# A change to a kernel

A Trainium2 kernel in raw Bass. Each change is traced through the code before it is run; then its result is given, and at the end why.

## The inputs

From the reference program:

~~~python
D_MODEL = 1024
BATCH = 1
SEQ = 512
DEPTH = 2
CHUNK = 64
LN_EPS = 1e-5
GMLP_HEADS = 4
GMLP_WIDTH = D_MODEL
GMLP_HEAD_DIM = GMLP_WIDTH // GMLP_HEADS
GMLP_BLOCK = 128
POOL_WINDOWS = (2, 4, 8, 16)
POOL_GROUPS = len(POOL_WINDOWS)
POOL_WIDTH = D_MODEL
POOL_GROUP_DIM = POOL_WIDTH // POOL_GROUPS
EVEN_IN = 3 * GMLP_WIDTH + 2 * POOL_WIDTH
EVEN_MIX = GMLP_WIDTH + POOL_WIDTH
MLA_HEADS = 16
MLA_NOPE = 128
MLA_ROPE = 64
MLA_V = 128
MLA_Q_RANK = 256
MLA_KV_RANK = 128
MLA_WIDTH = MLA_HEADS * MLA_V
ODD_IN = MLA_Q_RANK + MLA_KV_RANK + MLA_ROPE + MLA_WIDTH
ROPE_THETA = 10000.0
Q_BLOCK = 128
ATTN_SCALE = (MLA_NOPE + MLA_ROPE) ** -0.5
DEEPNORM_ALPHA = (2.0 * DEPTH) ** 0.25
DEEPNORM_BETA = (8.0 * DEPTH) ** -0.25
N_EVEN = (DEPTH + 1) // 2
N_ODD = DEPTH // 2
D_MIX = D_MODEL
D_RET = D_MIX // 2
D_SB = D_MIX - D_RET
RET_HEADS = 4
RET_HEAD_DIM = D_RET // RET_HEADS
SB_HEADS = 8
SB_HEAD_DIM = D_SB // SB_HEADS
ROPE_BASE = 10000.0
EPS = 1e-6
ADA_SCALE = 0.2
def setup_inputs(seed=0):
    out = dict(first_inputs(seed))
    for name, value in second_inputs(seed + 1).items():
        if name != "x":
            out[name + "_2"] = value
    return out
def setup_inputs(seed=0):
    import zlib
    import numpy as np
    out = dict(_drawn_inputs(seed))
    spreads = {}
    factors = {'ada_b': 8.0,
     'gmlp_norm_g': 8.0,
     'gmlp_norm_b': 8.0,
     'gmlp_bs': 8.0,
     'pool_b': 8.0,
     'pool_scale': 4.383,
     'mla_q_norm_g': 8.0,
     'mla_kv_norm_g': 8.0,
     'norm_g_2': 8.0,
     'b_ada_2': 3.576,
     'final_g_2': 2.809}
    for name, (base, spread) in spreads.items():
        noise = np.random.default_rng([zlib.crc32(name.encode()), seed]).standard_normal(out[name].shape)
        drawn = base * np.exp(spread * noise) if base else spread * noise
        out[name] = __import__('jax').numpy.asarray(drawn.astype(out[name].dtype))
    for name, factor in factors.items():
        out[name] = (out[name] * factor).astype(out[name].dtype)
    return out
~~~

## The kernel

This version passes the check below. Parts that the changes do not touch are left out, as marked.

~~~python
import itertools
from contextlib import ExitStack
import numpy as np
import concourse.bass as bass
from concourse import mybir
F32 = mybir.dt.float32
F32R = mybir.dt.float32r
I32 = mybir.dt.int32
ALU = mybir.AluOpType
ACT = mybir.ActivationFunctionType
AX = mybir.AxisListType
P = 128
D = 1024
S = 512
NB = S // P
DC = D // P
DEPTH = 4
HD = 256
GH = 4
# ... lines 20 to 27 left out
TILE = 2048
HEAD_COLS = 1280
QUARTER = 512
SEC = 8
# ... lines 32 to 48 left out
NCOL = _n
MAT = {}
_m = 0
for _name, _k in (("ident", P), ("ones", P), ("center", P), ("strict", P), ("edge", 4 * PAD)):
# ... lines 53 to 60 stand in the diff
REDUX_BEHIND = {19: GROUPS[2]}
PIECES_WITH = {}
_n = 2 * SEC
for _T in (*range(4, 37), *range(46, 53), *range(64, 70)):
# ... lines 65 to 67 left out
def plan_steps():
# ... lines 69 to 101 left out
    def stat(width, eps, mean, lhs, count_bank, banks, half=None, border=None):
# ... lines 103 to 114 left out
    def border(l, last):
        ln, both = l < 3, l == 2
# ... lines 117 to 122 left out
        def column_sums(half):
            d = stat(D, 0 if ln else 1, ln, "sums" if ln else "squares", 7, (6, 5) if ln else (6,), half, l)
            return d, stat(D, 1, False, "derived", 7, (4,), half, l) if both else None
# ... lines 126 to 130 left out
        for part in ("by_gain", "by_bias", "sq_gain", "sum2", "sum1") if both else ("sum2", "sum1"):
            to = at + 1 if both or l > 2 or at else 4
            out_half(1, at, to)
            columns_of(0, part)
            at = to
# ... lines 136 to 141 left out
        if both:
# ... lines 143 to 158 left out
        left = dict(s=s["stat"], rho=both and rho["stat"])
# ... lines 160 to 170 left out
        right = dict(s=s["stat"], rho=both and rho["stat"])
# ... lines 172 to 174 left out
        if both:
            steps.append(dict(op="fours", l=l, items=range(2, 3)))
            steps.append(dict(op="stat_bcast", **rho))
        if l < 4:
            steps.append(dict(op="fours", l=l, items=range(3 if both else 2, ITEMS)))
        blocks(2)
        steps[-1].update(right)
    for T in range(FIRST):
        st["T"] += 1
    steps.append(dict(op="opening"))
    first_values = [chunk("V", FIRST - 2, h=0, c=b) for b in range(NB)]
    del steps[-NB:]
    first_u = [chunk("U", FIRST - 1, n=n, sub=n) for n in range(2)]
# ... lines 188 to 238 left out
    for n in range(DC):
        if n > 0:
            T = begin()
        last = chunk("OUT0", T, n=n, l=0, tmp=False, halves=n == DC - 1)
# ... lines 243 to 282 left out
    for n in range(DC):
        T = begin()
        last = chunk("OUT1", T, n=n, l=1, tmp=False, halves=n == DC - 1)
        after_tile(T)
    border(2, [last])
    for l in (2, 3):
        base = 8 * (l - 2)
        norm = None
        for u in range(8):
# ... lines 292 to 301 left out
            for sub, kind in enumerate(("AQ", "AK")):
# ... lines 303 to 353 left out
        for i in range(4):
            if i > 0:
                T = begin()
            last = [chunk("OUT%d" % l, T, n=2 * i + sub, l=l, sub=sub, tmp=False, halves=i == 3) for sub in range(2)]
# ... lines 358 to 360 left out
def build(nc, wt, adat, colst, matst, rmatst, xt, pos, wst, bst, poolt, decayt, rot, out):
    steps, totals, tile_done, tmp_owner, redux_chunk, head_tile, spare_tiles = plan_steps()
    NT = totals["T"]
    wb, before_in, landed, last_tile = [], [], [], {}
    for T in range(NT):
        if T == FIRST - 1:
            kind = 5
        elif T in spare_tiles:
            kind = 2 + spare_tiles.index(T)
        else:
            kind = sum(t not in spare_tiles and t != FIRST - 1 for t in range(T)) % 2
        wb.append(kind)
        before_in.append(last_tile.get(kind, -1))
        arrives = 0 if T < FIRST else 32 if T < FIRST + 2 else 16
# ... lines 375 to 377 left out
    with ExitStack() as ctx:
        def sem(name):
            return ctx.enter_context(nc.semaphore(name))
        at = [(nc.sbuf_base + 31) // 32 * 32]
        def place(name, shape, dt, offset=None):
            n = 4 * int(np.prod(shape[1:]))
            n = (n + 31) // 32 * 32
            if offset is None:
                offset = at[0]
                at[0] += n
            return nc.alloc_sbuf_tensor_at(name, shape, dt, offset=offset)
        cols = place("cols", [P, NCOL], F32)
        mats = place("mats", [P, NMAT], F32)
# ... lines 391 to 394 left out
        cond = place("cond", [P, 16], F32)
# ... lines 396 to 428 left out
        w_raw = [place(f"w_raw{i}", [P, TILE], F32) for i in range(2)]
        w_hi = [place(f"w_hi{i}", [P, TILE], F32R) for i in range(2)]
        w_lo = [place(f"w_lo{i}", [P, TILE], F32R) for i in range(2)]
        ada_at = at[0]
        ada_raw = place("ada_raw", [P, 2, D], F32)
        acc = place("acc", [P, 2, D], F32)
# ... lines 435 to 439 left out
        tmp = place("tmp", [P, 4, S], F32)
        s_at = at[0]
        sum1 = place("sum1", [P, S], F32)
        sum2 = place("sum2", [P, S], F32)
# ... lines 444 to 451 stand in the diff
        mixa_hi = place("mixa_hi", [P, DC, S], F32R, area + 24 * KB)
        mixa_lo = place("mixa_lo", [P, DC, S], F32R, area + 40 * KB)
        poolw = place("poolw", [P, 4, 2, HD], F32, area + 56 * KB)
        ws = place("ws", [P, GH, P], F32, area + 64 * KB)
        bs = place("bs", [P, GH, P], F32, area + 66 * KB)
        rb = place("rb", [P, DC, P], F32, area + 68 * KB)
        padded = place("padded", [P, 4, PAD + S], F32, area + 64 * KB)
        rmats_raw = place("rmats_raw", [P, 4 * P], F32, area + 64 * KB + 4 * 4 * (PAD + S))
        mixb_hi = place("mixb_hi", [P, DC, S], F32R, h_at)
        mixb_lo = place("mixb_lo", [P, DC, S], F32R, h_at + 16 * KB)
        sz = place("sz", [P, MH, S], F32, area)
        mixc_lo = place("mixc_lo", [P, MH, S], F32R, area)
        mixc_hi = place("mixc_hi", [P, MH, S], F32R, h_at)
        b = area + 32 * KB
# ... lines 466 to 477 left out
        own, spare = wb[head_tile], wb[head_tile + 1]
        tail = [w_at[i] + 4 * HEAD_COLS for i in range(6)]
        p_even = [place(f"p_even{i}", [P, (i + 1) * P], F32, o)
                  for i, o in enumerate((tail[4 + own] + 12 * P, tail[2 + own] + 16 * P, tail[4 + own], tail[2 + own]))]
        p_odd = [place(f"p_odd{i}", [P, (i + 1) * P], F32, tmp_at + 4 * P * i * (i + 1) // 2) for i in range(NB)]
        q_rot = [[place(f"q_rot{i}{e}", [P, S], F32R, o) for e, o in enumerate(at2)]
                 for i, at2 in enumerate(((b + 30 * KB, b + 32 * KB), (tail[2 + spare], tmp_at + 4 * P * 10)))]
        v_tok = [place(f"v_tok{i}", [P, 2, 2 * P], F32, o) for i, o in enumerate((b + 12 * KB, tail[4 + spare]))]
# ... lines 486 to 494 left out
        by_gain = place("by_gain", [P, S], F32, area + 32 * KB)
        by_bias = place("by_bias", [P, S], F32, area + 34 * KB)
        sq_gain = place("sq_gain", [P, S], F32, area + 36 * KB)
        sq_part = place("sq_part", [P, S], F32, area + 38 * KB)
        decay = place("decay", [P, RH, S], F32, area)
        rot_c = place("rot_c", [P, S], F32, area + 8 * KB)
        rot_s = place("rot_s", [P, S], F32, area + 10 * KB)
        b = area + 12 * KB
# ... lines 503 to 524 left out
        for i, o in enumerate((area, area + 50 * KB, area + 50 * KB)):
            w_raw.append(place(f"spare_raw{i}", [P, TILE], F32, o))
            w_hi.append(place(f"spare_hi{i}", [P, TILE], F32R, o + 8 * KB))
            w_lo.append(place(f"spare_lo{i}", [P, TILE], F32R, o + 16 * KB))
        w_raw.append(place("first_raw", [P, TILE], F32, area + 40 * KB))
        w_hi.append(place("first_hi", [P, TILE], F32R, area + 48 * KB))
        w_lo.append(place("first_lo", [P, TILE], F32R, area + 56 * KB))
        bank = ctx.enter_context(nc.psum_tensor("bank", [P, 8, S], F32))
        ident = mats[:, MAT["ident"]:MAT["ident"] + P]
        ones = mats[:, MAT["ones"]:MAT["ones"] + P]
        center = mats[:, MAT["center"]:MAT["center"] + P]
        strict = mats[:, MAT["strict"]:MAT["strict"] + P]
        floors = rmats[:].rearrange("p a b -> p (a b)").bitcast(F32)
        def col(name, i=0, n=1):
            return cols[:, COL[name] + i:COL[name] + i + n]
        def f(t):
# ... lines 541 to 547 stand in the diff
        decay_in = sem("decay_in")
        w_landed = [sem(f"w_landed{i}") for i in range(5)]
        w_hi_done = sem("w_hi_done")
        w_lo_done = sem("w_lo_done")
# ... lines 552 to 559 stand in the diff
        open_acc = sem("open_acc")
        early_used = sem("early_used")
        ada_done = sem("ada_done")
        cond_done = sem("cond_done")
# ... lines 564 to 575 left out
        first_full = sem("first_full")
# ... lines 577 to 665 left out
        Z_AT = {(e, i): (t, c0) for t, tile in enumerate(Z_TILES) for e, i, c0 in tile}
# ... lines 667 to 673 left out
            def link(ins, behind=0):
                count[0] += 1
                ins.then_inc(in_order[name], 1)
                if count[0] > behind:
                    eng.wait_ge(in_order[name], count[0] - behind)
# ... lines 679 to 693 left out
        def pieces_summed(q):
            return q - 2 * SEC
        def split_count(T):
            return T + 1 - FIRST
        def k_slot(k):
            return wb[k // 4], slice(512 * (k % 4), 512 * (k % 4) + 512)
        piece_at = {}
        for units in GROUPS:
            for i in range(SEC * len(units)):
                piece_at[SEC * units[0] + i] = units, i
        ada_in = {}
        for q in range(2 * SEC, SEC * UNITS):
# ... lines 706 to 751 left out
        RET_INDEX = {d["stat"]: i for i, d in enumerate(d for d in stats if d["lhs"] == "ret2")}
# ... lines 753 to 763 left out
        FOURS = {d["C"]: kinds[i:i + 4] for i, d in enumerate(kinds) if (d["kind"], d.get("n", d.get("u"))) in
                 (("QC", 0), ("AQ", 0))}
        IN_FOURS = {C + i for C in FOURS for i in range(4)}
        BORDER_FOUR = dict(zip((1, 2, 3), FOURS.values()))
# ... lines 768 to 777 left out
        LAST_IN_HALVES = [d for d in kinds if d.get("halves")]
        HALF_COUNT = {d["C"]: i + 1 for i, d in enumerate(LAST_IN_HALVES)}
        CHUNK_BANK, RIGHT_BANK, BEFORE_IN_BANK, last_in = {}, {}, {}, {}
        for d in kinds:
# ... lines 782 to 796 left out
            if d.get("halves"):
# ... lines 798 to 814 left out
        before = None
# ... lines 816 to 820 left out
                before = d["post"]
            if d["op"] == "chunk":
                key = (d["kind"], d.get("l", 0), d.get("n", d.get("u", d.get("h"))), d.get("c", 0))
                post_of[key] = d["post"]
# ... lines 825 to 851 stand in the diff
                both = w_raw[wb[T]][:].rearrange("p (k d) -> p k d", k=4)
                for h in range(2):
                    src = wt[2 + h, :, D * part:D * part + D].rearrange("p (k d) -> p k d", k=4)
                    sp.dma_start(both[:, :, HD * h:HD * h + HD], src).then_inc(w_landed[wb[T]], 16)
            load_values(0)
            sp.dma_start(ws[:], wst).then_inc(layer0_in, 16)
            sp.dma_start(bs[:], bst).then_inc(layer0_in, 16)
            sp.dma_start(rmats_raw[:], rmatst).then_inc(rmats_in, 16)
            load_values(1)
            def load(T):
                if before_in[T] >= 0:
                    sp.wait_ge(w_lo_done, split_count(before_in[T]))
                if 2 <= before_in[T] - head_tile <= MH // 2:
                    sp.wait_ge(uv_lo_done, before_in[T] - head_tile - 1)
                if T == spare_tiles[0]:
                    sp.wait_ge(mixb_lo_done, DC)
                    sp.wait_ge(chunk_full, Y_CHUNK[3] + 1)
                elif T == spare_tiles[1]:
                    sp.wait_ge(pv_full, MH)
                elif T == spare_tiles[2]:
                    sp.wait_ge(ro_full, RH)
                n = cols_of[T]
                sp.dma_start(w_raw[wb[T]][:, 0:n], wt[T, :, 0:n]).then_inc(w_landed[wb[T]], 16)
            def pieces(T):
                for q in PIECES_WITH.get(T, ()):
# ... lines 877 to 883 stand in the diff
                    rows = slice(n * (i % w), n * (i % w) + n)
                    for e, u in enumerate(units):
                        sp.dma_start(ada_raw[n * e:n * e + n, q % 2, :],
                                     adat[SEC * u + i // w, rows, :]).then_inc(ada_landed[q % 2], 16)
            for T in range(NT):
                if T + 1 in spare_tiles:
                    load(T + 1)
                if T >= FIRST + 2 and T not in spare_tiles:
                    load(T)
                if T not in spare_tiles:
                    if T - 1 in spare_tiles:
                        pieces(T - 2)
                    pieces(T - 1)
                if T == FIRST + 2:
                    sp.wait_ge(chunk_full, U_CHUNK[1] + 1)
                    sp.dma_start(poolw[:], poolt).then_inc(pool_in, 16)
                if T == spare_tiles[0]:
                    sp.dma_start(posi[:], pos.partition_broadcast(P)).then_inc(layer0_in, 16)
                if T == head_tile + MH // 2 + DC + 1:
                    wait_tile_done(sp, T - 2)
                    sp.dma_start(decay[:], decayt).then_inc(decay_in, 16)
                    sp.dma_start(rot_c[:], rot[0]).then_inc(decay_in, 16)
                    sp.dma_start(rot_s[:], rot[1]).then_inc(decay_in, 16)
            for half, tok in enumerate(HALVES):
                for n in range(DC):
                    sp.wait_ge(fin_done, DC * half + n + 1)
                    sp.dma_start(out[:, n, tok], outf[:, n, tok]).then_inc(out_done, 16)
            sp.wait_ge(out_done, 32 * DC)
        @block.tensor
        def _(pe):
            def mm3(dst, ah, al, bh, bl, start, stop):
                pe.matmul(dst, ah, bl, start=start, stop=False, skip_group_check=True)
                pe.matmul(dst, al, bh, start=False, stop=False, skip_group_check=True)
                return pe.matmul(dst, ah, bh, start=False, stop=stop, skip_group_check=True)
            def keep_busy(n):
                for i in range(n):
                    pe.matmul(bank[:, 5, 0:NCOL - 1], cols[:, 0:P], cols[:, 0:NCOL - 1], start=True, stop=True)
            h_seen = [0]
            def wait_h(l, k):
                if 8 * l + k + 1 > h_seen[0]:
                    h_seen[0] = 8 * l + k + 1
# ... lines 925 to 950 stand in the diff
                              k == 0, k == DC - 1)
                    if k == DC - 1:
                        ins.then_inc(chunk_full, 1)
                if k == 3:
                    ins.then_inc(early_used, 1)
            def open_u(k):
                bf = wb[FIRST - 1]
                pe.wait_ge(open_lo, 2 * k + 2)
                for n in range(2):
                    a = k * HD + n * P
                    ins = mm3(bank[:, 4 + n, :], w_hi[bf][:, a:a + P], w_lo[bf][:, a:a + P], h_hi[:, k, :],
                              h_lo[:, k, :], k == 0, k == DC - 1)
                    if k == DC - 1:
# ... lines 964 to 979 stand in the diff
                                  stop=True).then_inc(rows_full, 1)
                h_seen[0] = DC
            def values(d):
                for v in d["of"]:
# ... lines 984 to 989 left out
                    for j in range(4):
                        k, w = 4 * d["part"] + j, slice(512 * j, 512 * j + 512)
                        ins = mm3(bank[:, bk, :], h_hi[:, k, blk], h_lo[:, k, blk], w_hi[wb[d["T"]]][:, w],
                                  w_lo[wb[d["T"]]][:, w], k == 0, k == DC - 1)
                    if d["part"] == 1:
                        ins.then_inc(chunk_full, 1)
            def fours(l, items):
# ... lines 997 to 1003 left out
                def product(d, k, tok, start, stop):
                    T, a = d["T"], k * HD + d["sub"] * P
                    return mm3(bank[:, CHUNK_BANK[d["C"]], tok], w_hi[wb[T]][:, a:a + P], w_lo[wb[T]][:, a:a + P],
# ... lines 1007 to 1027 left out
            def out_half(d):
                tok = HALVES[d["half"]]
                for c, k in d["pairs"]:
# ... lines 1031 to 1041 left out
                    a = k * P if l < 2 else order[k] * HD + c["sub"] * P
                    f_in = k if l == 1 else order[k] % DC
                    dst = bank[:, (RIGHT_BANK if d["half"] else CHUNK_BANK)[C], tok]
                    ins = mm3(dst, w_hi[wb[T]][:, a:a + P], w_lo[wb[T]][:, a:a + P], rh[:, f_in, tok],
# ... lines 1046 to 1048 left out
            def columns_of(d):
# ... lines 1050 to 1056 left out
                src = {"by_gain": by_gain, "by_bias": by_bias, "sq_gain": sq_gain, "sum2": sum2, "sum1": sum1}[part]
                to = {"sum2": 0, "sum1": 1 if border < 3 else 0, "by_gain": 2, "by_bias": 3, "sq_gain": 4}[part]
# ... lines 1059 to 1061 left out
                for b in (2 * half, 2 * half + 1):
                    pe.matmul(bank[:, 7, NB * to + b:NB * to + b + 1], src[:, b * P:(b + 1) * P], ones[:, 0:1],
                              start=first and b == 0, stop=False, skip_group_check=True)
            def last_sums(l, half):
# ... lines 1066 to 1068 left out
                weights = gain_cols[:, 0:n] if l == 1 else ones[:, 0:1]
# ... lines 1070 to 1073 left out
                for b in blocks:
                    pe.matmul(bank[:, 7, NB + b:NB * (n + 1):NB], x[:, DC - 1, b * P:(b + 1) * P], weights,
                              start=False, stop=True, skip_group_check=True)
                pe.wait_ge(last_sq, squares_counted(l, half))
                for b in blocks:
                    o = bank[:, 7, b:NB * 5:NB * 4] if l == 1 else bank[:, 7, b:b + 1]
                    ins = pe.matmul(o, sqr[:, b * P:(b + 1) * P], weights[:, 0:2] if l == 1 else weights, start=False,
                                    stop=True, skip_group_check=True)
                return ins
            def out_chunk(d, ks):
                kind, T = d["kind"], d["T"]
                for k in ks:
# ... lines 1086 to 1097 left out
                    ins = mm3(bank[:, CHUNK_BANK[d["C"]], :], w_hi[wb[T]][:, w], w_lo[wb[T]][:, w], rh, rl,
                              k == 0, k == 2 * DC - 1)
                return ins
            def out_part(d):
                T, C = d["T"], d["C"]
                for i in d["part"]:
# ... lines 1104 to 1109 left out
                    for c in range(2):
                        a = k * HD + c * P
                        ins = mm3(bank[:, (C + c) % 2, :], w_hi[wb[T]][:, a:a + P], w_lo[wb[T]][:, a:a + P],
# ... lines 1113 to 1115 left out
            def chunk(d, late=False, early=False):
                kind, T, C = d["kind"], d["T"], d["C"]
                between = kind == "AQ" and d["u"] == 1
                if C in IN_FOURS or d.get("halves"):
# ... lines 1120 to 1128 left out
                if kind == "redux":
                    n = len(d["units"])
                    pe.wait_ge(quarter_done, 1)
                    pe.wait_ge(ada_done, pieces_summed(SEC * (d["units"][-1] + 1)))
                    for j in range(DC):
                        ins = pe.matmul(dst[:, n * j:n * j + n], acc[:, d["group"] % 2, j * P:(j + 1) * P],
# ... lines 1135 to 1156 left out
                else:
                    order = MIX_ORDER if kind in ("OUT2", "OUT3") else range(DC)
                    for i, k in enumerate(order):
# ... lines 1160 to 1168 left out
                        a = k * HD + d["sub"] * P
                        ins = mm3(dst, w_hi[wb[T]][:, a:a + P], w_lo[wb[T]][:, a:a + P],
# ... lines 1171 to 1173 left out
            def head_qr(j):
# ... lines 1175 to 1182 left out
                for k in range(2):
                    w = slice(k * 384 + 2 * P, k * 384 + 3 * P)
                    ins = mm3(bank[:, 5, :], w_hi[wb[T]][:, w], w_lo[wb[T]][:, w],
                              qc_hi[:, k, :], qc_lo[:, k, :], k == 0, k == 1)
                ins.then_inc(qr_full, 1)
            def head_q(t):
# ... lines 1189 to 1192 left out
                for k in range(2):
                    w = slice(k * 384 + e * P, k * 384 + (e + 1) * P)
                    ins = mm3(bank[:, 7, :], w_hi[wb[T]][:, w], w_lo[wb[T]][:, w],
# ... lines 1196 to 1217 left out
            def head_scores(t, i):
# ... lines 1219 to 1230 left out
                pe.matmul(bank[:, bk, c], rot[:, q], kr_hi[:, 0:n], start=False, stop=True,
                          skip_group_check=True).then_inc(sc_full, 1)
# ... lines 1233 to 1260 left out
            def pair_scores(l, u, g):
                pe.wait_ge(post_done, post_of["AK", l, u, 0])
                for t, tile in enumerate(Z_TILES):
# ... lines 1264 to 1267 left out
                    for e, i, c0 in tile:
                        n, q = (i + 1) * P, slice(i * P, (i + 1) * P)
                        o = bank[:, Z_BANKS[u][t], c0:c0 + n]
                        pe.matmul(o, q_dup[:, e, q], k_both[:, e, 0:n], start=c0 == 0, stop=False,
                                  skip_group_check=True)
                        ins = pe.matmul(o, q_low[:, e, q], k_both[:, e, 0:n], start=False, stop=True,
                                        skip_group_check=True)
                    ins.then_inc(z_full, 1)
            for d in steps:
# ... lines 1277 to 1292 left out
                elif op == "gain_sums":
                    pe.wait_ge(gain_part_done, 1)
                    pe.matmul(bank[:, 7, 0:3], ones, gain_part[:], start=True, stop=True).then_inc(gain_full, 1)
# ... lines 1296 to 1316 left out
                elif op == "stat_cols":
# ... lines 1318 to 1324 left out
                    elif lhs == "squares":
                        pe.wait_ge(last_sq, squares_counted(d["border"] - 1, d["half"]))
                        for b in (2 * d["half"], 2 * d["half"] + 1):
                            ins = pe.matmul(bank[:, 7, b:b + 1], sqr[:, blocks[b]], column, start=False, stop=True,
                                            skip_group_check=True)
                    else:
# ... lines 1331 to 1337 left out
                        src = {"q2": kv_sq[:, 0, :], "kv2": kv_sq[:, 1, :], "ret2": ret_sq[:]}[lhs]
# ... lines 1339 to 1414 left out
                elif op == "att_mid":
                    u, l = d["u"], d["l"]
                    if u < SP_PAIRS:
                        s = SP_PAIRS * (l - 2) + u
                        pe.wait_ge(a_done, 5 * (s + 1))
                        for t, tile in enumerate(A_TILES):
# ... lines 1421 to 1438 left out
                elif op == "att_out":
                    u, l = d["u"], d["l"]
                    if u < SP_PAIRS:
                        s = SP_PAIRS * (l - 2) + u
                        pe.wait_ge(post_done, post_of["VT", l, u, 0])
                        for t, tile in enumerate(A_TILES):
                            pe.wait_ge(a_lo_done, 5 * s + t + 1)
                            for e, J, c0 in tile:
                                w = slice(c0, c0 + (NB - J) * P)
                                o = bank[:, 2 + e, J * P:S]
                                pe.matmul(o, av_both[:, J, e, :], sp_lo[:, t, w], start=(e, J) in ((0, 0), (1, 2)),
                                          stop=False, skip_group_check=True)
                                ins = pe.matmul(o, av_both[:, J, e, :], sp_hi[:, t, w], start=False,
                                                stop=(e, J) in ((0, 2), (1, 0)), skip_group_check=True)
                        ins.then_inc(ao_full, 1)
        @block.scalar
        def _(act):
            link = chain(act, "act")
            def split_tile(T):
                n = early_columns(T)
                act.wait_ge(w_landed[wb[T]], landed[T])
# ... lines 1460 to 1466 left out
                act.activation(w_hi[wb[T]][:, 0:n], w_raw[wb[T]][:, 0:n], ACT.Copy).then_inc(w_hi_done, 1)
            def split_late(T, c):
                act.wait_ge(v_full, 2 * (T - head_tile - 1))
                act.activation(w_hi[wb[T]][:, c], w_raw[wb[T]][:, c], ACT.Copy).then_inc(uv_hi_done, 1)
# ... lines 1471 to 1514 left out
            def split_heads(d):
                kind, src = d["kind"], bank[:, CHUNK_BANK[d["C"]], :]
                if kind == "VT":
                    wait_unit_out(act, d["g"] - 1)
                    ins = act.activation(av_high, src.rearrange("p (b e r) -> p b e r", b=NB, e=2), ACT.Copy)
                else:
                    wait_unit_scores(act, d["g"] - 1)
                    for e in range(2):
                        own, other = slice(64 * e, 64 * e + 64), slice(64 - 64 * e, P - 64 * e)
                        if kind == "AK":
                            ins = act.activation(k_both[own, e, :], src[own, :], ACT.Copy)
                        else:
                            act.activation(q_dup[own, e, :], src[own, :], ACT.Copy, scale=0.125)
                            ins = act.activation(q_dup[other, e, :], src[own, :], ACT.Copy, scale=0.125)
                ins.then_inc(chunk_taken, 1)
            def chunk(d):
# ... lines 1531 to 1547 left out
                src = bank[:, CHUNK_BANK[C], :]
                func, scale, bias = ACT.Copy, 1.0, 0.0
                if kind == "redux":
# ... lines 1551 to 1553 left out
                    dst, src = red[:, g % 2, 0:n], src[:, 0:n]
# ... lines 1555 to 1579 left out
                    func, dst = ACT.Silu, ag[:, g % 2, :]
                act.activation(dst, src, func, scale=scale, bias=bias).then_inc(chunk_taken, 1)
            def opening():
                act.wait_ge(cols_in, 16)
# ... lines 1584 to 1590 stand in the diff
                    act.activation(w_hi[bf][:, w], w_raw[bf][:, w], ACT.Copy).then_inc(open_hi, 1)
                    bk, shift, scale = 7 - k % 2, h_shift[:, 0, k:k + 1], h_scale[:, 0, k:k + 1]
# ... lines 1593 to 1599 stand in the diff
                        act.wait_ge(h_lo_done, k - 1)
                    act.activation(tmp[:, 2 + k % 2, :], x[:, k, :], ACT.Identity, scale=scale,
                                   bias=shift).then_inc(h_v_done, 1)
                act.wait_ge(early_used, 1)
                act.wait_ge(w_landed[wb[FIRST]], landed[FIRST])
                act.activation(w_hi[wb[FIRST]][:], w_raw[wb[FIRST]][:], ACT.Copy).then_inc(w_hi_done, 1)
# ... lines 1606 to 1779 left out
        def _(dve):
            link = chain(dve, "dve")
            def split_tile(T):
                n = early_columns(T)
                dve.wait_ge(w_hi_done, split_count(T))
                dve.tensor_tensor(w_lo[wb[T]][:, 0:n], w_raw[wb[T]][:, 0:n], f(w_hi[wb[T]][:, 0:n]),
                                  ALU.subtract).then_inc(w_lo_done, 1)
            def split_late(T, c):
                dve.wait_ge(uv_hi_done, T - head_tile - 1)
                dve.tensor_tensor(w_lo[wb[T]][:, c], w_raw[wb[T]][:, c], f(w_hi[wb[T]][:, c]),
                                  ALU.subtract).then_inc(uv_lo_done, 1)
            def ada_piece(q):
# ... lines 1792 to 1794 left out
                src = ada_raw[:, q % 2, :]
# ... lines 1796 to 1799 left out
                if k == 0:
# ... lines 1801 to 1803 left out
                    else:
                        dve.wait_ge(first_full, DC)
                    dve.tensor_scalar(acc[:, g % 2, :], src, c, None, ALU.mult).then_inc(ada_done, 1)
                else:
                    dve.wait_ge(ada_done, pieces_summed(q))
                    dve.scalar_tensor_tensor(acc[:, g % 2, :], src, c, acc[:, g % 2, :], ALU.mult,
# ... lines 1810 to 1813 left out
            def rope(src, ct, sn, turned, res, half, signal):
# ... lines 1815 to 1833 left out
            def chunk(d):
                kind, C, l, n = d["kind"], d["C"], d.get("l", 0), d.get("n")
                if d["post"] is None or d.get("halves"):
# ... lines 1837 to 1854 left out
                elif kind == "V":
                    h, c = d["h"], d["c"]
                    for i in range(2):
                        ins = dve.bn_stats(v_stats[:, i, :], t[:, i * HD:(i + 1) * HD])
# ... lines 1859 to 1864 left out
                    for i in range(2):
                        if h == 1:
                            dve.wait_ge(sv_full, 2 * (i + 1))
                        ins = dve.tensor_scalar(vn[:, i, c, :], t[:, i * HD:(i + 1) * HD],
# ... lines 1869 to 1877 left out
                elif kind == "XB":
                    g = d["g"]
                    win = WINDOWS[g]
                    src = padded[:, n % 2, :]
                    cur, step = src, 1
# ... lines 1883 to 1887 left out
                    edge = mats[:, MAT["edge"] + g * PAD:MAT["edge"] + g * PAD + win]
                    link(dve.tensor_tensor(cur[:, PAD:PAD + win], cur[:, PAD:PAD + win], edge, ALU.mult))
                    if g == 0:
                        dve.wait_ge(sv_full, 2 * GH)
                    if g >= 2:
                        dve.wait_ge(chunk_full, Y_CHUNK[g - 2] + 1)
                    ins = dve.scalar_tensor_tensor(pooled[:, g % 2, n % 2, :], cur[:, PAD:], 1.0 / win,
                                                   src[:, PAD:], ALU.mult, ALU.subtract)
# ... lines 1896 to 2036 left out
            def h_columns(l):
# ... lines 2038 to 2040 left out
                link(dve.tensor_scalar(h_scale[:, l, :], scale, 1.0, None, ALU.add))
                if l == 1:
                    link(dve.tensor_tensor(h_shift[:, 1, :], h_scale[:, 1, :], col("ln_b", 0, 8), ALU.mult))
                    link(dve.tensor_tensor(h_shift[:, 1, :], h_shift[:, 1, :], shift, ALU.add))
# ... lines 2045 to 2064 stand in the diff
                dve.tensor_tensor(w_lo[bf][:, w], w_raw[bf][:, w], f(w_hi[bf][:, w]), ALU.subtract).then_inc(open_lo, 1)
                bf, w = wb[FIRST - 1], slice(HD * k, HD * k + HD)
                dve.wait_ge(open_hi, 2 * k + 2)
                dve.tensor_tensor(w_lo[bf][:, w], w_raw[bf][:, w], f(w_hi[bf][:, w]), ALU.subtract).then_inc(open_lo, 1)
                h_low(k)
            def opening():
                dve.wait_ge(cond_done, 1)
                dve.tensor_scalar(mod[:, SEC:2 * SEC], col("ada_b", DC, DC), 1.0, None, ALU.add).then_inc(bias_done, 1)
                dve.tensor_scalar(eps_ln[:], col("eps", 0), 1.0 / ALPHA ** 2, None, ALU.mult)
                for src, dst, w in ((cond[:], cond_four, 4), (cond[:, 8:16], cond_pair, 2)):
                    n = P // w
# ... lines 2076 to 2085 stand in the diff
                dve.tensor_reduce(quarter[:], ident.rearrange("p (e r) -> p e r", e=4), AX.X,
                                  ALU.add).then_inc(quarter_done, 1)
                dve.wait_ge(rows_full, 1)
                for i in range(DC):
# ... lines 2090 to 2161 left out
            def head(t):
                here, ahead = 0 <= t < MH, t + 1 < MH
                T = splits_in(t)
                odd = (t + 1) // 2 if here and ahead and t % 2 == 1 else None
# ... lines 2166 to 2181 left out
                if odd:
                    rope_turned(odd)
# ... lines 2184 to 2190 left out
                if odd:
                    rope_low(odd, 0)
# ... lines 2193 to 2195 left out
                if odd:
                    rope_low(odd, 1)
# ... lines 2198 to 2212 left out
            for d in steps:
# ... lines 2214 to 2228 left out
                elif op == "chunk":
                    if d["kind"] == "XB" and d["n"] == 0:
                        dve.wait_ge(sv_full, 2 * GH)
                        dve.wait_ge(sv_taken, 2 * GH)
# ... lines 2233 to 2267 left out
                elif op == "gain_sums":
# ... lines 2269 to 2273 left out
                    dve.tensor_copy(gain_cols[:, 0:1], ones[:, 0:1])
# ... lines 2275 to 2413 left out
        def _(pool):
# ... lines 2415 to 2432 left out
            def opening():
                pool.wait_ge(const_in, 16)
# ... lines 2435 to 2437 left out
            for d in steps:
# ... lines 2439 to 2504 left out
                elif op == "head":
# ... lines 2506 to 2512 left out
                    if rope_pair_at(t) is not None:
# ... lines 2514 to 2518 left out
                        for i in range(4):
                            to, of = slice(32 * i, 32 * i + 32), slice(32 * (i ^ 1), 32 * (i ^ 1) + 32)
                            pool.tensor_tensor(rope_t[to, :], qr_f[of, :], sin1[of, :], ALU.mult).then_inc(qr_turned, 1)
                            pool.wait_ge(qr_turned, 4 * (j - 1) + i + 1)
def kernel(x, c, positions, ada_w, ada_b, ln_g, ln_b, e_w_in, gmlp_norm_g, gmlp_norm_b, gmlp_ws, gmlp_bs,
# ... lines 2524 to 2570 left out
    wt = np.stack(tiles)
# ... lines 2572 to 2587 left out
    matst = np.concatenate([
# ... lines 2589 to 2620 left out
~~~

## The check

Each version is built for the chip and then run in the instruction-level simulator with its race detector on. The run must end, and the outputs must be finite and agree with the reference within bounds. A version can fail by a data race, a semaphore race, a deadlock, NaN or inf, wrong values, a read of memory that it has not written, or a refusal by the build. The simulator fills memory that was never written with NaN and refuses most reads of bytes that still belong to an earlier tile.

## Change 1, to the kernel above

~~~diff
--- before.py
+++ after.py
@@ -53,8 +53,8 @@
     MAT[_name] = _m
     _m += _k
 NMAT = _m
-DIRECT = (0, 1, 2)
-SUMMED = tuple(k for k in range(8) if k not in DIRECT)
+PARTS = ((0, 1), (1, 2), (2, 4), (4, 6), (6, 8))
+PART_OF = {k: c for c, (k0, k1) in enumerate(PARTS) for k in range(k0, k1)}
 FIRST = 3
 GROUPS = ((0,), (1,), (2, 3, 4, 5), (6, 7, 8, 9), (10, 11))
 GROUP_OF = {u: g for g, units in enumerate(GROUPS) for u in units}
@@ -444,8 +444,10 @@
         sqr = place("sqr", [P, S], F32)
         area = at[0]
         KB = 1024
-        ada_first = [place(f"ada_first{k}", [P, 2, SEC, P], F32, o)
-                     for k, o in enumerate((*(area + 8 * KB * i for i in range(5)), ada_at, area, area + 8 * KB))]
+        ada_first = [[place(f"ada_first{c}{i}", [P, 2, SEC // len(at2), P * (k1 - k0)], F32, o) for i, o in enumerate(at2)]
+                     for c, ((k0, k1), at2) in enumerate(zip(PARTS, (
+                         (area,), (area + 8 * KB,), (area + 16 * KB, area + 24 * KB),
+                         (area + 32 * KB, ada_at), (area, area + 8 * KB))))]
         vn = place("vn", [P, 2, NB, HD], F32, area)
         pooled = place("pooled", [P, 2, 2, S], F32, area)
         park = place("park", [P, DC, S], F32, area + 8 * KB)
@@ -541,7 +543,7 @@
             return t.bitcast(F32)
         cols_in = sem("cols_in")
         const_in = sem("const_in")
-        x_landed = [sem(f"x_landed{i}") for i in range(DC)]
+        x_landed = [sem(f"x_landed{i}") for i in range(len(PARTS))]
         rmats_in = sem("rmats_in")
         layer0_in = sem("layer0_in")
         pool_in = sem("pool_in")
@@ -552,8 +554,8 @@
         uv_hi_done = sem("uv_hi_done")
         uv_lo_done = sem("uv_lo_done")
         ada_landed = [sem(f"ada_landed{i}") for i in range(2)]
-        ada_first_landed = [sem(f"ada_first_landed{i}") for i in range(DC)]
-        open_landed = [sem(f"open_landed{i}") for i in range(DC)]
+        ada_first_landed = [sem(f"ada_first_landed{i}") for i in range(2 * len(PARTS))]
+        open_landed = [sem(f"open_landed{i}") for i in range(len(PARTS))]
         bias_done = sem("bias_done")
         open_hi = sem("open_hi")
         open_lo = sem("open_lo")
@@ -825,27 +827,31 @@
         @block.sync
         def _(sp):
             sp.dma_start(cols[:], colst).then_inc(cols_in, 16)
-            def open_ada(k):
-                if k >= DC - 2:
-                    sp.wait_ge(first_full, k - (DC - 2) + 1)
-                src = adat[0:2 * SEC, :, P * k:P * k + P].rearrange("i p d -> p i d")
-                sp.dma_start(ada_first[k][:].rearrange("p e i d -> p (e i) d"), src).then_inc(ada_first_landed[k], 16)
-            def open_block(k):
-                sp.dma_start(x[:, k, :], xt[:, k, :]).then_inc(x_landed[k], 16)
-                bf, at0 = k_slot(k)
+            def open_ada(c):
+                k0, k1 = PARTS[c]
+                n = SEC // len(ada_first[c])
+                for i, to in enumerate(ada_first[c]):
+                    if c == 4:
+                        sp.wait_ge(open_acc, i + 1)
+                    src = adat[0:2 * SEC, :, P * k0:P * k1].rearrange("(e i) p d -> p e i d", e=2)
+                    for e in range(2):
+                        sp.dma_start(to[:, e, :, :], src[:, e, n * i:n * i + n, :]).then_inc(ada_first_landed[2 * c + i], 16)
+            def open_block(c):
+                k0, k1 = PARTS[c]
+                n = k1 - k0
+                sp.dma_start(x[:, k0:k1, :], xt[:, k0:k1, :]).then_inc(x_landed[c], 16)
+                bf, at0 = k_slot(k0)
+                both = w_raw[bf][:, at0.start:at0.start + 512 * n].rearrange("p (k d) -> p k d", k=n)
                 for h in range(2):
-                    sp.dma_start(w_raw[bf][:, at0.start + HD * h:at0.start + HD * h + HD],
-                                 wt[h, :, HD * k:HD * k + HD]).then_inc(open_landed[k], 16)
-                sp.dma_start(w_raw[wb[FIRST - 1]][:, HD * k:HD * k + HD],
-                             wt[GH, :, HD * k:HD * k + HD]).then_inc(open_landed[k], 16)
-            open_ada(0)
-            open_block(0)
-            sp.dma_start(mats[:], matst).then_inc(const_in, 16)
-            open_ada(1)
-            for k in range(1, DC):
-                if k + 1 < DC:
-                    open_ada(k + 1)
-                open_block(k)
+                    src = wt[h, :, HD * k0:HD * k1].rearrange("p (k d) -> p k d", k=n)
+                    sp.dma_start(both[:, :, HD * h:HD * h + HD], src).then_inc(open_landed[c], 16)
+                sp.dma_start(w_raw[wb[FIRST - 1]][:, HD * k0:HD * k1],
+                             wt[GH, :, HD * k0:HD * k1]).then_inc(open_landed[c], 16)
+            for c in range(len(PARTS)):
+                open_ada(c)
+                open_block(c)
+                if c == 0:
+                    sp.dma_start(mats[:], matst).then_inc(const_in, 16)
             def load_values(part):
                 T = FIRST + part
                 sp.wait_ge(open_lo, 8 * (part + 1))
@@ -877,7 +883,7 @@
                     if q >= 2 * SEC + 2:
                         sp.wait_ge(ada_done, pieces_summed(q - 1))
                     elif q == 2 * SEC:
-                        sp.wait_ge(open_acc, len(SUMMED))
+                        sp.wait_ge(open_acc, len(PARTS))
                     units, i = piece_at[q]
                     w = len(units)
                     n = P // w
@@ -925,26 +931,23 @@
                     pe.wait_ge(h_lo_done, h_seen[0])
             layer = [0]
             def open_columns(k):
-                bk = 7 - k % 2
-                if k in DIRECT:
-                    pe.wait_ge(ada_first_landed[k], 16)
-                    for e in range(2):
-                        for i in range(SEC):
-                            ins = pe.matmul(bank[:, bk, e:e + 1], ada_first[k][:, e, i, :], cond[:, i:i + 1],
-                                            start=i == 0, stop=i == SEC - 1, skip_group_check=True)
-                else:
-                    pe.wait_ge(const_in, 16)
-                    pe.wait_ge(open_acc, SUMMED.index(k) + 1)
-                    for e in range(2):
-                        ins = pe.matmul(bank[:, bk, e:e + 1], acc[:, k % 2, P * e:P * e + P], ones[:, 0:1],
-                                        start=True, stop=True)
+                c, bk = PART_OF[k], 7 - k % 2
+                k0, k1 = PARTS[c]
+                n = P * (k1 - k0)
+                pe.wait_ge(const_in, 16)
+                pe.wait_ge(open_acc, c + 1)
+                for e in range(2):
+                    for i in range(2):
+                        a = 2 * n * i + n * e + P * (k - k0)
+                        ins = pe.matmul(bank[:, bk, e:e + 1], acc[:, c % 2, a:a + P], ones[:, 0:1],
+                                        start=i == 0, stop=i == 1, skip_group_check=True)
                 ins.then_inc(first_full, 1)
             def open_values(k):
                 bf, w = k_slot(k)
                 pe.wait_ge(h_lo_done, k + 1)
                 pe.wait_ge(open_lo, 2 * k + 1)
                 for b in range(NB):
-                    if b == 2 and k + 1 in SUMMED:
+                    if b == 2 and k + 1 < DC:
                         open_columns(k + 1)
                     blk = slice(b * P, (b + 1) * P)
                     ins = mm3(bank[:, b, :], h_hi[:, k, blk], h_lo[:, k, blk], w_hi[bf][:, w], w_lo[bf][:, w],
@@ -964,16 +967,12 @@
                         ins.then_inc(chunk_full, 1)
             def opening():
                 pe.wait_ge(cols_in, 16)
-                keep_busy(3)
-                pe.wait_ge(cond_done, 1)
+                keep_busy(18)
                 open_columns(0)
-                keep_busy(4)
-                open_columns(1)
+                keep_busy(8)
                 for k in range(DC):
                     open_values(k)
                     open_u(k)
-                    if k + 2 in DIRECT:
-                        open_columns(k + 2)
                     if k == DC - 2:
                         pe.wait_ge(ws_done, 1)
                         pe.matmul(bank[:, 7, :], ones, ws[:].rearrange("p h t -> p (h t)"), start=True,
@@ -1584,7 +1583,7 @@
                 act.activation(cond[:], col("c", 0, 16), ACT.Silu).then_inc(cond_done, 1)
                 act.wait_ge(bias_done, 1)
                 for k in range(DC):
-                    act.wait_ge(open_landed[k], 48)
+                    act.wait_ge(open_landed[PART_OF[k]], 48)
                     bf, w = k_slot(k)
                     act.activation(w_hi[bf][:, w], w_raw[bf][:, w], ACT.Copy).then_inc(open_hi, 1)
                     bf, w = wb[FIRST - 1], slice(HD * k, HD * k + HD)
@@ -1593,7 +1592,7 @@
                     act.wait_ge(first_full, k + 1)
                     act.activation(shift, bank[:, bk, 0:1], ACT.Identity, bias=col("ada_b", k))
                     link(act.activation(scale, bank[:, bk, 1:2], ACT.Identity, bias=mod[:, SEC + k:SEC + k + 1]))
-                    act.wait_ge(x_landed[k], 16)
+                    act.wait_ge(x_landed[PART_OF[k]], 16)
                     act.activation(h_hi[:, k, :], x[:, k, :], ACT.Identity, scale=scale,
                                    bias=shift).then_inc(h_hi_done, 1)
                     if k >= 2:
@@ -2045,20 +2044,25 @@
                 else:
                     link(dve.tensor_copy(h_shift[:, l, :], shift))
                 dve.tensor_tensor(h_scale[:, l, :], h_scale[:, l, :], gain, ALU.mult).then_inc(cols_done, 1)
-            def open_piece(k):
-                even, odd = acc[:, k % 2, 0:2 * P], acc[:, k % 2, 2 * P:4 * P]
-                dve.wait_ge(ada_first_landed[k], 16)
-                if k - 2 in SUMMED:
-                    dve.wait_ge(first_full, k - 1)
-                for i in range(SEC):
-                    to = (odd if i % 2 else even).rearrange("p (e d) -> p e d", e=2)
-                    src, c = ada_first[k][:, :, i, :], cond[:, i:i + 1]
+            def open_piece(c, pieces):
+                k0, k1 = PARTS[c]
+                n, halves = P * (k1 - k0), ada_first[c]
+                if c >= 2 and 0 in pieces:
+                    dve.wait_ge(first_full, PARTS[c - 2][1])
+                for i in pieces:
+                    j, i2 = i * len(halves) // SEC, i % (SEC // len(halves))
+                    if i2 == 0:
+                        dve.wait_ge(ada_first_landed[2 * c + j], 32)
+                    to = acc[:, c % 2, 2 * n * (i % 2):2 * n * (i % 2) + 2 * n].rearrange("p (e d) -> p e d", e=2)
+                    src, by = halves[j][:, :, i2, :], cond[:, i:i + 1]
                     if i < 2:
-                        ins = dve.tensor_scalar(to, src, c, None, ALU.mult)
+                        ins = dve.tensor_scalar(to, src, by, None, ALU.mult)
                     else:
-                        ins = dve.scalar_tensor_tensor(to, src, c, to, ALU.mult, ALU.add)
-                    link(ins, int(i < SEC - 1))
-                dve.tensor_tensor(even, even, odd, ALU.add).then_inc(open_acc, 1)
+                        ins = dve.scalar_tensor_tensor(to, src, by, to, ALU.mult, ALU.add)
+                    if i < SEC - 1:
+                        link(ins, 1)
+                    else:
+                        ins.then_inc(open_acc, 1)
             def open_low(k):
                 bf, w = k_slot(k)
                 dve.wait_ge(open_hi, 2 * k + 1)
@@ -2076,10 +2080,18 @@
                     for e in range(w):
                         for i in range(w):
                             dve.tensor_copy(dst[n * e:n * e + n, :, i], src[n * i:n * i + n, :]).then_inc(cond_spread, 1)
-                for k in range(DC):
-                    if k + 1 in SUMMED:
-                        open_piece(k + 1)
-                    open_low(k)
+                half = SEC // 2
+                open_piece(0, range(SEC))
+                open_low(0)
+                open_piece(1, range(SEC))
+                open_piece(2, range(half))
+                open_low(1)
+                for c, (k0, k1) in enumerate(PARTS[2:], 2):
+                    open_piece(c, range(half, SEC))
+                    open_low(k0)
+                    if c + 1 < len(PARTS):
+                        open_piece(c + 1, range(half))
+                    open_low(k0 + 1)
                 dve.wait_ge(layer0_in, 32)
                 dve.memset(ws[64:P, :, 0:64], 0.0).then_inc(ws_done, 1)
                 split_tile(FIRST)
~~~

### Trace

1. The diff, in order.
   - `PARTS` and `PART_OF` replace `DIRECT` and `SUMMED`.
   - `ada_first` becomes a list of one or two buffers per part, at `area`..`area + 40 KB` and `ada_at`.
   - `x_landed` and `open_landed` have 5 entries, `ada_first_landed` has 10.
   - SP `open_ada(c)` and `open_block(c)` load by part.
   - The ada piece gate waits `open_acc` 5.
   - PE `open_columns` always reads `acc` (banks 6 and 7); `cond_done` is no longer waited for; `keep_busy` runs 18 and 8 (bank 5).
   - ACT waits index by part.
   - DVE `open_piece(c, pieces)` is split and drops the final add; `opening` has a new order.

2. Space. Parts 0 and 1 take [P,2,8,128] F32 = 8192 bytes at `area` and `area+8K`. Part 2 takes two [P,2,4,256] = 8192 bytes at 16K and 24K. Part 3 takes 8192 bytes at 32K and 8192 at `ada_at`, exactly `ada_raw` (2*1024*4). Part 4 reuses 0 and 8K. `first_raw` starts at 40K, so nothing overlaps it. The names `ada_first00`, `10`, `20`, `21`, ... are distinct. Semaphores go from 24 to 20 over these three lists.

3. DMA shapes. `adat[0:16, :, P*k0:P*k1]` viewed as "(e i) p d -> p e i d" gives [128,2,8,d]. For c=2, i=1, e=1 the source is i rows 4:8 into `to[:, 1, :, :]` = [128,4,256]; the shapes agree. For c=0 it is rows 0:8, [128,8,128]. Each buffer gets 2 DMAs on `ada_first_landed[2*c+i]`, total 32; the largest index is 9 of 10. DVE waits 32, the full sum, so the two in-flight DMAs sharing the semaphore cannot satisfy it early.

4. `open_block`. Does a part straddle a weight slot? `k_slot(2)` is `wb[0]`, 1024:1536, n=2 covers 1024:2048. `k_slot(4)` is `wb[1]`, 0:512, covers 0:1024. `k_slot(6)` covers 1024:2048. No part crosses k=4. `both[:, :, 256h:256h+256]` is [128,n,256], the same as `src`. Three DMAs give 48, and ACT waits `open_landed[PART_OF[k]], 48`. x gets one DMA of [128,n,512], 16, waited as 16.

5. Is the part 4 buffer overwritten while still read? `if c == 4: sp.wait_ge(open_acc, i + 1)`: i=0 overwrites `area`, read by part 0, after `open_acc` 1; i=1 overwrites 8K, read by part 1, after 2. The increment sits on piece 7, the last reader of that part, and VectorE is strict FIFO. Both e DMAs come after the wait. `ada_raw` is overwritten by q=16 only after `open_acc` 5, past part 3's reads (4). That closes both reuses.

6. DVE dependency chain in one part. i=0 and i=1 write even and odd. After i=1, `link(ins, 1)` waits for i=0; i=2 reads even. After i=2 it waits for i=1; i=3 reads odd. After i=6 it waits for i=5; i=7 reads odd from i=5. For a split part, after i=3 the wait covers i=2, so i=4 is safe; after i=4 the wait covers the previous linked instruction, i=3 or something later, so i=5 is safe. Every read-modify-write is covered.

7. Piece 7 carries `open_acc` while piece 6 wrote the even half and only the wait for piece 5 was made. Can PE read even early? PE waits `open_acc` c+1, posted when piece 7 completes. The Trainium skill on the tensor engine calls ACT/DVE strict FIFO. The code uses the same form elsewhere: in `split_heads` several activations are followed by one `ins.then_inc(chunk_taken, 1)`. Pieces 6 and 7 have the same shape, on one engine in order. No overtaking is possible on that model.

8. Layout of `acc`. Writer: `2n*(i%2)`, then (e d) with d = n. Reader: `a = 2n*i + n*e + P*(k-k0)`. For n=256, i=1, e=1, k-k0=1: 512+256+128 = 896, end 1024 = D. For n=128: 256+128 = 384, end 512. They agree. The sum of even and odd over partitions equals the former `tensor_tensor` add then sum.

9. PSUM flags. Column 0: start, then accumulate and stop. Column 1: start clears the bank's bits but not data; column 0 is already complete. Column 1 then accumulates properly. The Trainium skill on PSUM says `first_mm` clears bits, not data, so column 0's value stays. Both operands are fp32 in SBUF.

10. Banks 6 and 7 against ACT. `open_columns(k+1)` writes the bank read for k-1. It stands after `pe.wait_ge(h_lo_done, k + 1)`, and h for k comes after ACT's reads for k-1. `open_columns(1)` uses bank 6, unused before. `open_columns(7)` uses bank 6, clear of the bank 7 `ws` product at k=6. `keep_busy` uses bank 5 before `open_u(0)` starts it anew in the same queue.

11. Reuse of `acc`. Part 2 writes `acc[0]` after `first_full` 1, part 3 writes `acc[1]` after 2, part 4 writes `acc[0]` after `PARTS[2][1]` = 4, past k=2 and 3. PE's only read of part 0 is k=0 and of part 1 is k=1. The later `ada_piece` has a branch waiting `first_full` 8; its other branch is left out.

12. Removed waits. PE no longer reads `cond`, so `cond_done` is not needed there. `ones` is covered by `const_in` in every `open_columns`. DVE still waits `cond_done` at the head of `opening`. `ident` for `quarter` is reached after an h chain that includes PE's `const_in`.

13. Deadlock, first trips. DVE piece 0 gives `open_acc` 1; PE columns 0 give `first_full` 1; ACT makes h 0; `open_low(0)` finishes. PE in `open_values(0)` at b=2 waits `open_acc` 2; DVE piece 1 comes next with no PE wait, then part 2's first half needs `first_full` 1, met. `open_low(1)` needs `first_full` 2, which PE posts. Middle: part 2's rest gives 3; `open_columns(2)` in `open_values(1)`; `open_low(2)`; part 3's first half needs 2, met; `open_low(3)` needs `open_columns(3)` in `open_values(2)`, part 2 again, met. `open_low(4)` needs `open_acc` 4, posted just before.

14. Last trip. Part 4's first half follows `open_low(4)` and needs `first_full` 4, met; `open_low(5)`; rest gives 5; `open_low(6)`, `open_low(7)`. All eight k are covered. SP needs only `open_acc` 1 and 2 before loading part 4, and those depend only on parts 0 and 1. No cycle appears.

15. Nothing found. The riskiest new access is PE's read of the even half of `acc`, written by piece 6 but signalled by piece 7; in-order VectorE completion and `pe.wait_ge(open_acc, c + 1)` close it. The forecast is a pass.

Verdict before the run: it passes the check (chance of passing: 90 in 100).

### Result

The version passed the check. It also gave the right result on a Trainium2 chip.

## Why change 1 passed

A near version failed with a semaphore race:

~~~text
SemaphoreRace: DVE (I-10206) waits for semaphore $124 ada_first_landed2 >= 32, which can be met by SP (I-217) (incremented it to 16), SP (I-218) (incremented it to 32) and also by SP (I-219) (incremented it to 48), SP (I-220) (incremented it to 64): on hardware the wait may pass after either.
~~~

From that version to this one (the hunks that bear on the fault; 2 others are left out):

~~~diff
--- before.py
+++ after.py
@@ -555,5 +555,5 @@
         uv_lo_done = sem("uv_lo_done")
         ada_landed = [sem(f"ada_landed{i}") for i in range(2)]
-        ada_first_landed = [sem(f"ada_first_landed{i}") for i in range(len(PARTS))]
+        ada_first_landed = [sem(f"ada_first_landed{i}") for i in range(2 * len(PARTS))]
         open_landed = [sem(f"open_landed{i}") for i in range(len(PARTS))]
         bias_done = sem("bias_done")
@@ -836,5 +836,5 @@
                     src = adat[0:2 * SEC, :, P * k0:P * k1].rearrange("(e i) p d -> p e i d", e=2)
                     for e in range(2):
-                        sp.dma_start(to[:, e, :, :], src[:, e, n * i:n * i + n, :]).then_inc(ada_first_landed[c], 16)
+                        sp.dma_start(to[:, e, :, :], src[:, e, n * i:n * i + n, :]).then_inc(ada_first_landed[2 * c + i], 16)
             def open_block(c):
                 k0, k1 = PARTS[c]
@@ -2045,13 +2045,13 @@
                     link(dve.tensor_copy(h_shift[:, l, :], shift))
                 dve.tensor_tensor(h_scale[:, l, :], h_scale[:, l, :], gain, ALU.mult).then_inc(cols_done, 1)
-            def open_piece(c):
+            def open_piece(c, pieces):
                 k0, k1 = PARTS[c]
                 n, halves = P * (k1 - k0), ada_first[c]
-                if c >= 2:
+                if c >= 2 and 0 in pieces:
                     dve.wait_ge(first_full, PARTS[c - 2][1])
-                for i in range(SEC):
+                for i in pieces:
                     j, i2 = i * len(halves) // SEC, i % (SEC // len(halves))
                     if i2 == 0:
-                        dve.wait_ge(ada_first_landed[c], 32 * (j + 1))
+                        dve.wait_ge(ada_first_landed[2 * c + j], 32)
                     to = acc[:, c % 2, 2 * n * (i % 2):2 * n * (i % 2) + 2 * n].rearrange("p (e d) -> p e d", e=2)
                     src, by = halves[j][:, :, i2, :], cond[:, i:i + 1]
~~~

The riskiest place was the arrival of the ada data. From part 2 on, a part fills two buffers, each with two DMAs, and DVE reads the first buffer while the second may still be landing. In this version each buffer has its own count: `then_inc(ada_first_landed[2 * c + i], 16)` totals 32, and `dve.wait_ge(ada_first_landed[2 * c + j], 32)` asks for all of it.

In the near version all four DMAs of part 2 (SP I-217 to I-220) raised `ada_first_landed2` to 64, and the wait was `32 * (j + 1)`, so 32 for the first buffer. The message says that I-219 and I-220 can also meet that wait. The Trainium skill on DMA gives the mechanism: engines finish independently, so the increments of a later DMA can fill an earlier one's count, with bytes still stale. The rule follows from both: a count proves landing only if every increment it does not need is ordered after the wait or after the increments it counts.

The rest also holds. Each `open_acc` increment follows the last read of its part's buffers, and SP's `sp.wait_ge(open_acc, i + 1)` guards their reuse by part 4. `dve.wait_ge(first_full, PARTS[c - 2][1])`, at 1, 2 and 4, guards `acc`. The split piece order forms no cycle.

The trace in hindsight. Step 3 decided it: two DMAs of 16 per entry of `ada_first_landed`, index `2 * c + i`, and a wait for the full 32. Recounted: the semaphore lists go from 24 to 20, the largest index is 9, the `acc` read ends at 1024, and the `first_full` waits are 1, 2 and 4. The result settles step 7's doubt about piece 6, whose write is signalled only by piece 7: the race checker accepts it and the chip's values were right. Step 11 rested partly on a left-out branch of `ada_piece`, and step 12 on the left-out body of `h_low`, through which DVE joins the h chain; the run shows no fault at either.

To carry over. When one load is split into several DMAs that are consumed in stages, check for each stage that its wait needs every increment on that semaphore that is ordered neither after the wait nor after the increments it counts, or that the stage has a semaphore of its own.
